# A change to a kernel

A Trainium2 kernel in Tile. Each change is traced through the code before it is run; then its result is given, and at the end why.

## The inputs

From the reference program:

~~~python
D_MODEL = 1024
BATCH = 1
SEQ = 256
DEPTH = 2
CTX_LEN = 256
GRID_W = 64
N_ADA = 9
D_FF = 2816
NORM_EPS = 1e-6
MIX_WIDTH = 512
ATTN_HEADS = 8
ATTN_KV_HEADS = 2
HEAD_DIM = 64
WINDOW = 128
ATTN_BLOCK = 128
ROPE_BASE = 10000.0
NEG_INF = -1e30
LRU_WIDTH = MIX_WIDTH
LRU_BLOCKS = 8
LRU_CONV = 4
LRU_C = 8.0
RWKV_HEADS = 8
RWKV_HEAD = 64
RWKV_WIDTH = RWKV_HEADS * RWKV_HEAD
RWKV_DECAY_RANK = 64
RWKV_A_RANK = 64
RWKV_G_RANK = 128
RWKV_LN_EPS = 64e-5
N_BRANCH = 3
ATTN_Q_COLS = ATTN_HEADS * HEAD_DIM
ATTN_KV_COLS = ATTN_KV_HEADS * HEAD_DIM
ATTN_COLS = ATTN_Q_COLS + 2 * ATTN_KV_COLS
LRU_COLS = 2 * LRU_WIDTH
RWKV_COLS = 3 * RWKV_WIDTH + 2 * RWKV_DECAY_RANK + 2 * RWKV_A_RANK + RWKV_G_RANK
GATE_COLS = N_BRANCH * D_MODEL
IN_COLS = ATTN_COLS + LRU_COLS + RWKV_COLS + GATE_COLS
kernel_name = 'hybrid_dit_gqa_rglru_rwkv7_macaron'
~~~

The reference program's inputs, by name, type and shape:

~~~text
x: float32 [1, 256, 1024]
c: float32 [1, 1024]
ctx: float32 [1, 256, 1024]
c_ctx: float32 [1024]
ada_w: float32 [2, 1024, 9216]
ada_b: float32 [2, 9216]
norm_g: float32 [2, 3, 1024]
ffn_w_gu: float32 [2, 2, 1024, 5632]
ffn_w_d: float32 [2, 2, 2816, 1024]
w_in: float32 [2, 1024, 6784]
attn_q_gain: float32 [2, 64]
attn_k_gain: float32 [2, 64]
attn_sink: float32 [2, 8]
lru_conv_w: float32 [2, 4, 512]
lru_conv_b: float32 [2, 512]
lru_gate_w: float32 [2, 2, 2, 8, 64, 64]
lru_gate_b: float32 [2, 2, 2, 512]
lru_lambda: float32 [2, 2, 512]
rwkv_mu: float32 [2, 2, 1920]
rwkv_w_up: float32 [2, 2, 64, 512]
rwkv_w0: float32 [2, 2, 512]
rwkv_a_up: float32 [2, 2, 64, 512]
rwkv_a0: float32 [2, 2, 512]
rwkv_g_up: float32 [2, 128, 512]
rwkv_k_k: float32 [2, 512]
rwkv_k_a: float32 [2, 512]
rwkv_r_k: float32 [2, 512]
rwkv_ln_g: float32 [2, 512]
rwkv_ln_b: float32 [2, 512]
branch_proj: float32 [2, 3, 512, 1024]
w_out: float32 [2, 1024, 1024]
~~~

## The kernel

This version passes the check below. Parts that the changes do not touch are left out, as marked.

~~~python
from contextlib import ExitStack
import numpy as np
import concourse.bass as bass
import concourse.tile as tile
from concourse import mybir
F32 = mybir.dt.float32
F32R = mybir.dt.float32r
I32 = mybir.dt.int32
AF = mybir.ActivationFunctionType
ALU = mybir.AluOpType
PSUM = bass.MemoryType.PSUM
P = 128
D = 1024
KD = D // P
T = 512
SEG = 256
DFF = 2816
NF = DFF // P
L = 2
CH = 64
SPILL = {2: 0, 3: 1, 10: 2, 11: 3}
RELOAD = {2: "z4", 3: "z5", 10: "z8", 11: "z9"}
NCH = T // CH
FRONT, BACK, RATE = 45.0, 50.0, (2.3, 1.9, 1.6)
E05 = float(np.exp(np.float32(-0.5)))
FIRST = 5
FF_GROUPS = ((0, 8), (8, 16), (16, 22))
R_MU, R_W0, R_A0, R_KK, R_KA, R_RK, R_LNG, R_LNB, R_CW, R_CB, R_GB, R_LAM, R_QG = (
    0, 30, 38, 46, 50, 54, 58, 62, 66, 82, 86, 102, 110)
def _host_consts():
# ... lines 31 to 56 left out
    inv = (np.float32(10000.0) ** (-np.arange(nf, dtype=f) / f(nf))).astype(f)
    row, col = (tok // 64).astype(f), (tok % 64).astype(f)
    cos, sin = np.zeros((P, SEG), f), np.zeros((P, SEG), f)
    for i in range(P):
        d = i % 64
        ang = (row if d < 32 else col) * inv[d % 16]
        cos[i] = np.cos(ang)
        sin[i] = np.sin(ang) * (-1 if d % 32 < 16 else 1)
# ... lines 65 to 72 left out
def build(tc, a, out, upto=99, dbg=None):
# ... lines 74 to 76 left out
    with es:
        cpool = es.enter_context(tc.tile_pool(name="const", bufs=1, reuse_waits="tile"))
        vec = es.enter_context(tc.tile_pool(name="vec", bufs=2, reuse_waits="tile"))
        wraw = es.enter_context(tc.tile_pool(name="wraw", bufs=3, reuse_waits="tile"))
        wspl = es.enter_context(tc.tile_pool(name="wspl", bufs=2, reuse_waits="tile"))
        hp = es.enter_context(tc.tile_pool(name="hp", bufs=1, reuse_waits="tile"))
        small = es.enter_context(tc.tile_pool(name="small", bufs=1, reuse_waits="tile"))
        mm = es.enter_context(tc.tile_pool(name="mm", bufs=2, space=PSUM))
        ax = es.enter_context(tc.tile_pool(name="ax", bufs=3, space=PSUM))
        ch = es.enter_context(tc.tile_pool(name="ch", bufs=3, space=PSUM))
        def mmt(name):
            return mm.tile([P, T], F32, tag="mm", name=name)
        def axt(name):
            return ax.tile([P, T], F32, tag="ax", name=name)
        def cht(name):
            return ch.tile([P, T], F32, tag="ch", name=name)
        ident = cpool.tile([P, P], F32, name="ident")
        ones = cpool.tile([P, P], F32, name="ones")
        nc.scalar.dma_start(out=ident, in_=a["k_ident"])
        cts = {}
        for n, sh in (("sel", [P, 5, 32]), ("selT", [P, 5, P]), ("blk", [P, P]), ("rmask", [P, 2, P]), ("smask", [P, T])):
            cts[n] = cpool.tile(sh, F32, name=n)
        sel, selT, blk, rmask, smask = (cts[n] for n in ("sel", "selT", "blk", "rmask", "smask"))
        va, vb, sk = [], [], []
        def cols(ps_name, rows, n, dst, tag, l):
            ps = axt(ps_name)
            nc.tensor.transpose(ps[:, 0:n], rows, ident[0:n, 0:n])
            c = vec.tile([P, n], F32, tag=tag, name=f"{tag}{l}")
            nc.vector.tensor_copy(c, ps[:, 0:n])
            dst.append(c)
        def vectors_a(l, pool, q):
            ra = pool.tile([96, P], F32, name=f"ra{l}")
            def load():
                q.dma_start(out=ra[0:72], in_=a["ada_b"][l].rearrange("(r c) -> r c", c=P))
                q.dma_start(out=ra[72:96], in_=a["norm_g"][l].rearrange("n (r c) -> (n r) c", c=P))
            return load, lambda: cols(f"pva{l}", ra, 96, va, "va", l)
        def vectors_b(l, pool, q):
            rb = pool.tile([112, P], F32, name=f"rb{l}")
            def load():
# ... lines 116 to 124 left out
                t = vec.tile([P, 8], F32, tag="sk", name=f"sk{l}")
# ... lines 126 to 130 left out
        def hold(name):
            held["cm"] = tc.tile_pool(name=f"wx{name}", bufs=1, side="right", reuse_waits="tile")
            held["pool"] = held["cm"].__enter__()
        def wload(src, kt=KD, slot=None):
# ... lines 135 to 138 left out
            raw = wraw.tile([P, KD * P], F32, tag="raw", name=f"wr{n}")
            nc.sync.dma_start(out=view(raw), in_=src.rearrange("(k p) c -> p k c", p=P))
            if slot is None:
                hi = wspl.tile([P, KD * P], F32R, tag="hi", name=f"wh{n}")
                lo = wspl.tile([P, KD * P], F32R, tag="lo", name=f"wl{n}")
            else:
                hi, lo = (held["pool"].tile([P, KD * P], F32R, tag=f"{t}{slot}", name=f"w{t}{n}") for t in "hl")
# ... lines 146 to 148 left out
        def gemm_steps(ps, w, xh, xl, kt, c0=0, c1=T):
            hi, lo = w
            for k in range(kt):
                for j, (wt, xt) in enumerate(((hi, xh), (hi, xl), (lo, xh))):
                    nc.tensor.matmul(ps[:, c0:c1], wt[:, k], xt(k)[:, c0:c1],
                                     start=(k == 0 and j == 0), stop=(k == kt - 1 and j == 2))
                    yield
        def gemm(*args):
            for _ in gemm_steps(*args):
                pass
        def split(hi, lo, src, eng=None):
            nc.scalar.copy(hi, src)
            nc.vector.tensor_tensor(lo, src, hi.bitcast(F32), ALU.subtract)
        def conditioning(init):
            cr = init.tile([16, P], F32, tag="crow", name="cr")
            nc.sync.dma_start(out=cr[0:8], in_=a["c_ctx"].rearrange("(r c) -> r c", c=P))
            nc.sync.dma_start(out=cr[8:16], in_=a["c"].rearrange("o (r c) -> (o r) c", c=P))
            ct = init.tile([16, P], F32, tag="crow2", name="ct")
            nc.scalar.activation(ct, cr, AF.Tanh, scale=0.5)
            nc.vector.scalar_tensor_tensor(ct, ct, 1.0, cr, ALU.add, ALU.mult)
            pc = axt("pc")
            nc.tensor.transpose(pc[:, 0:16], ct, ident[0:16, 0:16])
            nc.vector.tensor_scalar(sc, pc[:, 0:16].rearrange("p (s k) -> p k s", s=2), 0.5, None, ALU.mult)
        mT = []
        for l in range(L):
            t = vec.tile([P, 2, 72], F32, tag="mT", name=f"mT{l}")
            mT.append(t)
        def ada(l, i0, i1):
            st = {}
            def chunk(i, k):
                n = 2 * (min(i + 2, i1) - i)
                if k == 0:
                    st["ps"] = axt(f"ad{l}_{i}")
                    st["row"] = cur["ada"].tile([P, T], F32, tag="adrow", name=f"adrow{l}_{i}")
                    nc.gpsimd.memset(st["row"], 0.0)
                ps = st["ps"]
                w = cur["ada"].tile([P, 4 * T], F32, tag="adw", name=f"adw{l}_{i}_{k}", bufs=4)
                nc.sync.dma_start(out=w[:, 0:n * T], in_=a["ada_w"][l][k * P:(k + 1) * P, i * D:i * D + n * T])
                for q in range(n):
                    nc.tensor.matmul(ps[32 * q:32 * q + 2], sc[:, k], w[:, q * T:(q + 1) * T], start=(k == 0), stop=(k == KD - 1),
                                     tile_position=(0, 32 * q))
                if k == KD - 1:
                    for q in range(n):
                        nc.scalar.copy(st["row"][32 * q:32 * q + 2], ps[32 * q:32 * q + 2])
            def finish(i):
                n = 2 * (min(i + 2, i1) - i)
                pt = axt(f"adt{l}_{i}")
                for j in range(4):
                    nc.tensor.matmul(pt[:, 8 * j:8 * j + 8], st["row"][:, j * P:(j + 1) * P], pair, start=True, stop=True)
                c = slice(8 * i, 8 * i + 4 * n)
                for s in range(2):
                    nc.vector.tensor_tensor(mT[l][:, s, c].rearrange("p (q j) -> p q j", j=4),
                                            pt[:, 0:32].rearrange("p (j q s) -> p s q j", s=2, j=4)[:, s, 0:n],
                                            va[l][:, c].rearrange("p (q j) -> p q j", j=4), ALU.add)
            steps = []
            for i in range(i0, i1, 2):
                steps += [lambda i=i, k=k: chunk(i, k) for k in range(KD)] + [lambda: None] + [lambda i=i: finish(i)]
            return steps
        cur = {}
        def ada_pool(es2, name):
            cur["ada"] = es2.enter_context(tc.tile_pool(name=f"fa{name}", bufs=1, reuse_waits="tile"))
        def run_all(steps):
            for f in steps:
                f()
        def load_x(pool, x, s, t):
            xr = pool.tile([P, D], F32, tag="xr", name=f"xr{s}{t}", bufs=2)
            nc.scalar.dma_start(out=xr, in_=a["x" if s else "ctx"][0, t * P:(t + 1) * P])
            for h in range(2):
                ps = axt(f"xt{s}{t}{h}")
                for k in range(4):
                    nc.tensor.transpose(ps[:, k * P:(k + 1) * P], xr[:, (h * 4 + k) * P:(h * 4 + k + 1) * P], ident)
                c = (s * 2 + t) * P
                eng = nc.vector.tensor_copy if h else nc.scalar.copy
                eng(x[:, h * 4:h * 4 + 4, c:c + P], ps.rearrange("p (k c) -> p k c", c=P))
        def rsqrt_small(small, y, v, n):
            t = small.tile([P, n], F32, tag="nw", name="nw")
            yi = y.bitcast(I32)
            nc.vector.tensor_scalar(yi, v.bitcast(I32), 1, None, ALU.logical_shift_right)
            nc.vector.tensor_scalar(yi, yi, -1, 0x5f3759df, ALU.mult, ALU.add)
            for _ in range(3):
                nc.vector.tensor_tensor(t, y, y, ALU.mult)
                nc.vector.scalar_tensor_tensor(t, t, -0.5, v, ALU.mult, ALU.mult)
                nc.vector.scalar_tensor_tensor(y, t, 1.5, y, ALU.add, ALU.mult)
        h_hi = hp.tile([P, KD, T], F32R, name="h_hi")
        h_lo = hp.tile([P, KD, T], F32R, name="h_lo")
        def norm(l, n, pool):
            A = pool.tile([P, 2, KD], F32, tag="A", name=f"A{l}{n}")
            m = mT[l]
            def segment(s):
                nm = f"{l}{n}{s}"
                c0 = s * SEG
                cs = slice(c0, c0 + SEG)
                nt = SEG // P
                nc.vector.scalar_tensor_tensor(A[:, s], m[:, s, (3 * n + 1) * 8:(3 * n + 2) * 8], 1.0,
                                               va[l][:, 72 + n * 8:80 + n * 8], ALU.add, ALU.mult)
                ss = pool.tile([P, SEG], F32, tag="ss", name=f"ss{nm}")
                for k in range(KD):
                    if k == 0:
                        nc.scalar.square(ss, x[:, k, cs])
                    else:
                        sq = pool.tile([P, SEG], F32, tag="sq", name=f"sq{nm}{k}")
                        nc.scalar.square(sq, x[:, k, cs])
                        eng = nc.gpsimd if k < KD - 1 else nc.vector
                        eng.tensor_tensor(ss, ss, sq, ALU.add)
                pq = axt(f"pq{nm}")
                for j in range(nt):
                    nc.tensor.matmul(pq[:, j:j + 1], ss[:, j * P:(j + 1) * P], ones[:, 0:1], start=True, stop=True)
                v = pool.tile([P, nt], F32, tag="nv", name=f"nv{nm}")
                y = pool.tile([P, nt], F32, tag="ny", name=f"ny{nm}")
                nc.vector.tensor_scalar(v, pq[:, 0:nt], 1.0 / D, 1e-6, ALU.mult, ALU.add)
                rsqrt_small(pool, y, v, nt)
                dg = pool.tile([P, SEG], F32, tag="sq", name=f"dg{nm}")
                for j in range(nt):
                    nc.vector.tensor_scalar(dg[:, j * P:(j + 1) * P], ident, y[:, j:j + 1], None, ALU.mult)
                pb = axt(f"pb{nm}")
                nc.tensor.matmul(pb[:, 0:SEG], ones, dg, start=True, stop=True)
                for k in range(KD):
                    xr = pool.tile([P, SEG], F32, tag="xr", name=f"xn{nm}{k}")
                    sh = m[:, s, 3 * n * 8 + k:3 * n * 8 + k + 1]
                    nc.vector.scalar_tensor_tensor(xr, x[:, k, cs], A[:, s, k:k + 1], pb[:, 0:SEG], ALU.mult, ALU.mult)
                    nc.scalar.activation(h_hi[:, k, cs], xr, AF.Identity, bias=sh)
                    nc.vector.scalar_tensor_tensor(h_lo[:, k, cs], xr, sh, h_hi[:, k, cs].bitcast(F32), ALU.add, ALU.subtract)
            return segment
        def first_tiles(tiles):
            out = []
            for i, (src, c0, name) in enumerate(tiles):
                w = wload(src, KD, i - 2 if i > 1 else None)
                ps = cht(name) if i > 1 else mmt(name)
                gemm(ps, w, lambda k: h_hi[:, k], lambda k: h_lo[:, k], KD, SEG, T)
                out.append((ps, w))
            for (ps, w), (src, c0, name) in zip(out, tiles):
                if c0 == 0:
                    gemm(ps, w, lambda k: h_hi[:, k], lambda k: h_lo[:, k], KD, 0, SEG)
            return [ps for ps, w in out]
        def last_tiles(src, kt, xh, xl, done, nxt, name):
            ws = {}
            order = list(range(KD - 5)) + list(range(KD - 3, KD)) + [KD - 5, KD - 4]
            for k in order:
                w = ws[k] = wload(src(k), kt, k - (KD - 3) if k >= KD - 3 else None)
                ps = mmt(f"{name}{k}b")
                gemm(ps, w, xh, xl, kt, SEG, T)
                done(ps, k, 1)
            nxt(1)
            for k in [KD - 5, KD - 4] + list(range(KD - 3, KD)) + list(range(KD - 5)):
                w = ws[k] if k >= KD - 5 else wload(src(k), kt)
                ps = mmt(f"{name}{k}a")
                gemm(ps, w, xh, xl, kt, 0, SEG)
                done(ps, k, 0)
            nxt(0)
        def resid(ps, l, coef, k, s):
            cs = slice(s * SEG, (s + 1) * SEG)
            nc.vector.scalar_tensor_tensor(x[:, k, cs], ps[:, cs], coef[:, s, k:k + 1], x[:, k, cs], ALU.mult, ALU.add)
        def ffn(l, idx, c0=0, extra=(), nxt=None):
            extra = list(extra)
            due = [0.0, len(extra) / (2.0 * NF + 3 * KD - 4)]
            def fill():
                due[0] += due[1]
                while extra and due[0] >= 1:
                    extra.pop(0)()
                    due[0] -= 1
            n = 0 if idx == 0 else 2
            coef = small.tile([P, 2, KD], F32, tag="coef", name=f"cf{l}{idx}")
            wgu = lambda i, o: a["ffn_w_gu"][l, idx][:, o * DFF + i * P:o * DFF + (i + 1) * P]
            with tc.tile_pool(name=f"ff{l}{idx}", bufs=2, reuse_waits="tile") as fp, tc.tile_pool(name=f"fg{l}{idx}", bufs=10, reuse_waits="tile") as gp, \
                    ExitStack() as e2:
                if extra:
                    ada_pool(e2, f"{l}{idx}")
                pre = {}
                if c0 == 0:
                    keys = [(i, o) for i in range(3) for o in range(2)][:FIRST]
                    pre = dict(zip(keys, first_tiles([(wgu(*k), 0, f"gu{l}{idx}_{k[0]}_{k[1]}") for k in keys])))
                for (ga, gb) in FF_GROUPS:
                    gt = []
                    for i in range(ga, gb):
                        pp = []
                        for o in range(2):
                            ps = pre.pop((i, o), None)
                            if ps is None:
                                w = wload(wgu(i, o))
                                ps = mmt(f"gu{l}{idx}_{i}_{o}")
                                gemm(ps, w, lambda k: h_hi[:, k], lambda k: h_lo[:, k], KD, c0)
                            pp.append(ps)
                            fill()
                        th = fp.tile([P, T], F32, tag="th", name=f"th{i}")
                        nc.scalar.activation(th[:, c0:], pp[0][:, c0:], AF.Tanh, scale=0.5)
                        nc.vector.scalar_tensor_tensor(th[:, c0:], th[:, c0:], 1.0, pp[0][:, c0:], ALU.add, ALU.mult)
                        nc.vector.tensor_tensor(th[:, c0:], th[:, c0:], pp[1][:, c0:], ALU.mult)
                        gh = gp.tile([P, T], F32R, tag="gh", name=f"gh{i}")
                        gl = gp.tile([P, T], F32R, tag="gl", name=f"gl{i}")
                        split(gh[:, c0:], gl[:, c0:], th[:, c0:])
                        gt.append((gh, gl))
                    if ga == 0:
                        nc.vector.tensor_scalar(coef, mT[l][:, :, (3 * n + 2) * 8:(3 * n + 3) * 8], 0.25, None, ALU.mult)
                    kt = gb - ga
                    src = lambda k: a["ffn_w_d"][l, idx][ga * P:gb * P, k * P:(k + 1) * P]
                    if gb == NF and nxt:
                        run_all(extra)
                        with tc.tile_pool(name=f"nm{l}{idx}", bufs=2, reuse_waits="tile") as np_:
                            last_tiles(src, kt, lambda q: gt[q][0], lambda q: gt[q][1],
                                       lambda ps, k, s: resid(ps, l, coef, k, s), norm(*nxt, np_), f"dn{l}{idx}_{ga}_")
                        break
                    for k in range(KD):
                        w = wload(src(k), kt)
                        ps = mmt(f"dn{l}{idx}_{ga}_{k}")
                        gemm(ps, w, lambda q: gt[q][0], lambda q: gt[q][1], kt, c0)
                        for s in range(c0 // SEG, 2):
                            resid(ps, l, coef, k, s)
                        fill()
        def head_rows(ps, sq, slot, q0, first, last):
            for q in range(q0, 4):
                nc.tensor.matmul(ps[32 * q:32 * q + 32, 0:P], sel[:, slot], sq[:, q * P:(q + 1) * P],
                                 start=first(q), stop=last, tile_position=(0, 32 * q))
        def head_rsqrt(pool, tmp, tag, ps, q0, scale, c, op, name):
            p0 = 32 * q0
            vyt = tmp.tile([P, T], F32, tag=tag, name=f"hv{name}")
            v, y, t = (vyt[:, i * P:(i + 1) * P] for i in range(3))
            rsE = pool.tile([P, 4, P], F32, tag="hrs", name=f"hrs{name}", bufs=1)
            nc.gpsimd.memset(rsE, 0.0)
            nc.vector.tensor_scalar(v[p0:], ps[p0:, 0:P], scale, c, ALU.mult, op)
            yi = y[p0:].bitcast(I32)
            nc.vector.tensor_scalar(yi, v[p0:].bitcast(I32), 1, None, ALU.logical_shift_right)
            nc.vector.tensor_scalar(yi, yi, -1, 0x5f3759df, ALU.mult, ALU.add)
            for i in range(3):
# ... lines 372 to 375 left out
                else:
                    for q in range(q0, 4):
                        r = slice(32 * q, 32 * q + 32)
                        nc.vector.scalar_tensor_tensor(rsE[r, q], t[r], 1.5, y[r], ALU.add, ALU.mult)
            return rsE
        def head_bcast(rsE, slot, c0, name):
            pb = axt(f"hb{name}{slot}")
            nc.tensor.matmul(pb[:, c0:], selT[:, slot], rsE[:].rearrange("p q c -> p (q c)")[:, c0:], start=True, stop=True)
            return pb
        def win(l, ci, c0=0, pst=mmt):
            w = wload(a["w_in"][l][:, ci * P:(ci + 1) * P])
            ps = pst(f"win{l}_{ci}")
            gemm(ps, w, lambda k: h_hi[:, k], lambda k: h_lo[:, k], KD, c0)
            return ps
        def seg3(ap):
            return ap.rearrange("p (s t) -> p s t", s=2)
        def attention(l, yd, meanwhile):
# ... lines 393 to 395 left out
            with tc.tile_pool(name=f"at{l}", bufs=2, reuse_waits="tile") as ap:
                tab = {}
                for n, sh in (("cos", [P, SEG]), ("sin", [P, SEG]), ("wmask", [P, 2, P])):
                    tab[n] = ap.tile(sh, F32, tag=n, name=f"{n}{l}", bufs=1)
                    nc.scalar.dma_start(out=tab[n], in_=a["k_" + n])
                cos, sin, wmask = tab["cos"], tab["sin"], tab["wmask"]
                raw = ap.tile([P, 5, T], F32, tag="qk", name=f"qk{l}", bufs=1)
                pss = axt(f"qkss{l}")
                first = first_tiles([(a["w_in"][l][:, s * P:(s + 1) * P], qc if s < 4 else 0, f"win{l}_{s}") for s in range(5)])
                for s in range(5):
# ... lines 406 to 408 left out
                    sq = ap.tile([P, T], F32, tag="sq", name=f"qsq{l}{s}")
                    nc.scalar.square(sq[:, c0:], ps[:, c0:])
                    q0 = c0 // P
                    head_rows(pss, sq, s, q0, lambda q: s == 0 or (s == 4 and q < qs), s == 4)
                ps = win(l, 5)
                vT = ap.tile([P, T], F32, tag="vT", name=f"vT{l}", bufs=1)
# ... lines 415 to 418 left out
                vt = ap.tile([P, 4, P], F32, tag="vt", name=f"vt{l}", bufs=1)
                nc.vector.tensor_copy(vt, pv.rearrange("p (t c) -> p t c", t=4))
                rsE = head_rsqrt(ap, ap, "sq", pss, 0, 1.0 / 64, 1e-6, ALU.add, f"a{l}")
                for s in (4, 0, 1, 2, 3):
# ... lines 423 to 427 left out
                    sh = ap.tile([P, SEG], F32, tag="sh", name=f"sh{l}{s}")
# ... lines 429 to 436 left out
                ks = ap.tile([P, T], F32, tag="ks", name=f"ks{l}", bufs=1)
                nc.scalar.copy(ks[0:64], raw[64:128, 4])
                nc.vector.tensor_copy(ks[64:128], raw[0:64, 4])
                for s in ((1, 0) if full else (1,)):
                    nk = T if s else SEG
                    nkt = nk // P
                    yt = ap.tile([P, 2, T], F32, tag="yt", name=f"yt{l}{s}")
                    stage = {}
                    def scores(hd):
# ... lines 446 to 449 left out
                        mx = ap.tile([P, 8], F32, tag="mx", name=f"mx{l}{s}{hd}", bufs=3)
                        pr = ap.tile([P, 2, T], F32, tag="pr", name=f"pr{l}{s}{hd}")
# ... lines 452 to 470 left out
                    def values(hd):
                        gk = hd // 4
                        pr, mx = stage.pop(hd)
                        pT = ap.tile([P, 4, SEG], F32, tag="pT", name=f"pT{l}{s}{hd}")
# ... lines 475 to 496 left out
                    yo = ap.tile([P, 4, SEG], F32, tag="yo", name=f"yo{l}{s}", bufs=1)
# ... lines 498 to 506 left out
        def lru(l, yd):
            full = l < L - 1
            qc = 0 if full else SEG
            V = vb[l]
            with tc.tile_pool(name=f"lr{l}", bufs=2, reuse_waits="tile") as lp:
                gw = lp.tile([P, 16, P], F32, tag="gw", name=f"gw{l}", bufs=1)
# ... lines 513 to 517 left out
                sv = lp.tile([P, 8, 8], F32, tag="sv", name=f"sv{l}", bufs=1)
# ... lines 519 to 535 left out
                gb = lp.tile([P, 16], F32, tag="gb", name=f"gb{l}", bufs=1)
                nc.vector.tensor_scalar(gb, V[:, R_GB:R_GB + 16], 0.5, None, ALU.mult)
                NB = 1
                for f0 in range(0, 4, NB):
                    th = lp.tile([P, NB, 2, T], F32, tag="th", name=f"th{l}{f0}")
                    aa = lp.tile([P, NB, 2, T], F32, tag="aa", name=f"aa{l}{f0}")
                    bb = lp.tile([P, NB, 2, T], F32, tag="bb", name=f"bb{l}{f0}")
                    gl = lp.tile([P, NB, T], F32, tag="gl", name=f"gl{l}{f0}")
                    for fi in range(NB):
                        f = f0 + fi
                        ps = win(l, 6 + f, 0, cht)
                        xc = lp.tile([P, T], F32, tag="xc", name=f"xc{l}{f}", bufs=1)
# ... lines 548 to 555 left out
                        for d in range(2):
                            tg = []
                            for gi in range(2):
# ... lines 559 to 561 left out
                                t = lp.tile([P, T], F32, tag=f"tg{gi}", name=f"tg{l}{f}{d}{gi}", bufs=1)
# ... lines 563 to 571 left out
                        u, w, o = ps[:, qc:], gl[:, fi, qc:], lp.tile([P, T], F32, tag="gu", name=f"gu{l}{f}", bufs=1)
# ... lines 573 to 579 left out
                    for fi in range(NB):
                        f = f0 + fi
                        hh = []
                        for d in range(2):
                            nc.vector.scalar_tensor_tensor(bb[:, fi, d], th[:, fi, d], 0.5, bb[:, fi, d], ALU.mult, ALU.mult)
                            A, B, H = aa[:, fi, d], bb[:, fi, d], th[:, fi, d]
# ... lines 586 to 592 left out
                        y = lp.tile([P, T], F32, tag="yl", name=f"yl{l}{f}", bufs=1)
# ... lines 594 to 597 left out
        def rwkv_inputs(l, rk, tmp, z, zd):
            full = l < L - 1
            qc = 0 if full else SEG
            V = vb[l]
            mm3 = rk.tile([P, 15], F32, tag="mm3", name=f"mm3{l}")
            nc.vector.tensor_tensor(mm3, V[:, R_MU:R_MU + 15], V[:, R_MU + 15:R_MU + 30], ALU.add)
            nc.vector.tensor_scalar(mm3, mm3, -1.0, 1.0, ALU.mult, ALU.add)
            for i in (4, 5, 6, 7, 12, 13, 8, 9, 10, 11, 0, 1, 2, 3, 14):
                c0 = qc if (i < 4 or i == 14) else 0
                ps = win(l, 14 + i, c0)
                if i in SPILL:
                    t = tmp.tile([P, T], F32, tag="zs", name=f"zs{l}_{i}")
                else:
                    t = rk.tile([P, T], F32, tag=f"z{i}", name=f"z{l}_{i}")
# ... lines 612 to 621 left out
        def step_view(ap, d):
            v = seg3(ap)
            return v if d == 0 else v[:, :, ::-1]
        def rwkv(l, rk, z, zd, yd, fill, beside, before_last):
            full = l < L - 1
            qc = 0 if full else SEG
            V = vb[l]
# ... lines 629 to 631 left out
            with ExitStack() as ey:
                ex = ExitStack()
                rx = ex.enter_context(tc.tile_pool(name=f"rx{l}", bufs=1, side="right", reuse_waits="tile"))
                rt = rx
                wup, aup = (rx.tile([P, T], F32, tag=n, name=f"{n}{l}") for n in ("wup", "aup"))
                hv = rx.tile([P, 28], F32, tag="hv28", name=f"hv{l}")
                st, Y = {}, {}
                def setup():
# ... lines 640 to 651 left out
                    for f in range(4):
                        sq = rt.tile([P, T], F32, tag="km", name=f"ksq{l}{f}", bufs=1)
# ... lines 654 to 658 left out
                def outputs():
                    ry = ey.enter_context(tc.tile_pool(name=f"ry{l}", bufs=1, reuse_waits="tile"))
                    W = Y["W"] = ry.tile([P, 2, NCH, 2, 2, CH], F32, tag="W", name=f"W{l}")
                    for d in range(2):
                        nc.gpsimd.memset(W[0:64, d, :, :, 0], 0.0)
                    Y["oss"] = ry.tile([P, P], F32, tag="oss", name=f"oss{l}")
                    Y["S"] = ry.tile([P, (NCH - 1) * 2 * CH], F32, tag="S", name=f"S{l}")
                    st["pool"] = ry
                def prepare(f):
                    fc = slice(f * P, (f + 1) * P)
                    nm = f"{l}{f}"
                    for i, m in ((f, r_), (8 + f, v_)):
                        if i in SPILL:
                            m[f] = rk.tile([P, T], F32, tag=RELOAD[i], name=f"zr{l}_{i}")
# ... lines 673 to 675 left out
                    kk = rt.tile([P, T], F32, tag="kk", name=f"kk{nm}", bufs=1)
# ... lines 677 to 679 left out
                    ar = rp.tile([P, 2, NCH, P], F32, tag="ar", name=f"ar{nm}")
                    bt = rp.tile([P, 3, 2, NCH, 2, CH], F32, tag="bt", name=f"bt{nm}")
                    pc = rp.tile([P, 2, NCH], F32, tag="pc", name=f"pc{nm}")
                    if not full:
                        nc.gpsimd.memset(ar[:, :, 0:NCH // 2, 0:CH], 0.0)
                    bon = rt.tile([P, T], F32, tag="bon", name=f"bon{nm}", bufs=1)
                    for d in range(2):
# ... lines 687 to 691 left out
                        tw = rt.tile([P, T], F32, tag=f"tw{d}", name=f"tw{nm}{d}")
                        ta = rt.tile([P, T], F32, tag="ta", name=f"ta{nm}{d}", bufs=1)
# ... lines 694 to 700 left out
                        Pp = rt.tile([P, NCH, CH + 1], F32, tag="Pp", name=f"Pp{nm}{d}", bufs=1)
# ... lines 702 to 706 left out
                        km = rt.tile([P, T], F32, tag="km", name=f"km{nm}{d}", bufs=1)
# ... lines 708 to 757 left out
                def decay(f):
                    nm = f"{l}{f}"
                    ar, bt, pc = st[f]
                    bkT = bt[:, 0].rearrange("p d j h c -> p d j (h c)")
                    for d in range(2):
                        nc.gpsimd.tensor_tensor(bkT[:, d], bkT[:, d], pc[:, d, :, None].to_broadcast([P, NCH, P]), ALU.mult)
                        for j4 in range(2):
                            pk = axt(f"pk{nm}{d}{j4}")
                            for j in range(4):
                                nc.tensor.transpose(pk[:, j * P:(j + 1) * P], bkT[:, d, j4 * 4 + j], ident)
                            nc.scalar.copy(bkT[:, d, j4 * 4:j4 * 4 + 4], pk.rearrange("p (j c) -> p j c", j=4))
                            yield 1
                xz = {}
                def invert(f):
                    nm = f"{l}{f}"
                    ar, bt, pc = st[f]
                    XZ = rx.tile([P, 1184], F32, tag="XZ", name=f"XZ{nm}")
                    xz[f] = XZ
                    Tu = bt[:, 2].rearrange("p d j h c -> p (d j h) c")
                    X = XZ[0:64, 0:1024].rearrange("p (s t) -> p s t", s=32)
# ... lines 778 to 795 left out
                def invert_rest(f):
                    nm = f"{l}{f}"
                    ar, bt, pc = st[f]
                    XZ = xz[f]
                    Tu = bt[:, 2].rearrange("p d j h c -> p (d j h) c")
                    X = XZ[0:64, 0:1024].rearrange("p (s t) -> p s t", s=32)
                    Dt = XZ[:, 0:512].rearrange("p (u s) -> p u s", s=16)
                    Q = XZ[:, 512:1024].rearrange("p (u s) -> p u s", s=16)
# ... lines 804 to 825 left out
                    XZ = XZ[:, 0:1024].rearrange("p (s t) -> p s t", s=32)
# ... lines 827 to 841 left out
                def values(f):
                    nm = f"{l}{f}"
                    ar, bt, pc = st[f]
                    W = Y["W"]
# ... lines 846 to 895 left out
                def recur(f):
# ... lines 897 to 899 left out
                    S = Y["S"].rearrange("p (j d c) -> p j d c", j=NCH - 1, d=2)
# ... lines 901 to 954 left out
                def front(f):
                    if f == 0:
                        yield from setup()
                    yield from prepare(f)
                    yield from pairs(f)
                    yield from side_by_side((invert(f), 11.0), (decay(f), 4.0))
                    yield from invert_rest(f)
                def back(f):
                    yield from values(f)
                    yield from recur(f)
                def finish(fs, pool):
                    rsO = head_rsqrt(pool, pool, "hvo", Y["oss"], qc // P, 1.0 / 64, 64e-5, ALU.add, f"o{l}{fs[0]}")
                    gup = pool.tile([P, T], F32, tag="gup", name=f"gup{l}{fs[0]}")
                    nc.sync.dma_start(out=gup, in_=a["rwkv_g_up"][l])
                    yield 4
                    for f in fs:
                        pb = head_bcast(rsO, f, qc, f"o{l}")
                        oc = r_[f]
                        nc.vector.tensor_tensor(oc[:, qc:], oc[:, qc:], pb[:, qc:], ALU.mult)
                        nc.scalar.activation(oc[:, qc:], oc[:, qc:], AF.Identity, bias=col(R_LNB + f), scale=col(R_LNG + f))
                        pg = axt(f"pg{l}{f}")
                        nc.tensor.matmul(pg[:, qc:], gup[:, f * P:(f + 1) * P], sgd[:, qc:], start=True, stop=True)
                        nc.vector.tensor_tensor(oc[:, qc:], oc[:, qc:], pg[:, qc:], ALU.mult)
                        nc.sync.dma_start(out=yd[:, f, qc:], in_=oc[:, qc:])
                        yield 3
                due = [0.0]
                def run(rate, *parts):
                    for c in side_by_side(*parts):
                        due[0] += c * rate
                        fill(int(due[0]))
                        due[0] -= int(due[0])
# ... lines 986 to 993 left out
        def side_by_side(*parts):
            at = [[0.0, g, n] for g, n in parts]
            while at:
                p = min(at, key=lambda q: q[0] / q[2])
                c = next(p[1], None)
                if c is None:
                    at.remove(p)
                else:
                    p[0] += c
                    yield c / len(parts)
        def gates(l, gd):
            qc = 0 if l < L - 1 else SEG
            load = lambda i: wload(a["w_in"][l][:, (29 + i) * P:(30 + i) * P])
            w = load(0)
            for i in range(3 * KD):
                wn_ = load(i + 1) if i + 1 < 3 * KD else None
                ps = mmt(f"win{l}_{29 + i}")
                yield from gemm_steps(ps, w, lambda k: h_hi[:, k], lambda k: h_lo[:, k], KD, qc)
                t = small.tile([P, T], F32, tag="gt", name=f"gt{l}{i}")
                nc.scalar.activation(t[:, qc:], ps[:, qc:], AF.Tanh, scale=0.5)
                nc.sync.dma_start(out=gd[i // KD][:, i % KD, qc:], in_=t[:, qc:])
                w = wn_
        def branch(l, b, mp, acc, yd, gd):
            qc = 0 if l < L - 1 else SEG
            yh = mp.tile([P, 4, T], F32R, tag="yh", name=f"yh{l}{b}", bufs=2)
            yl = mp.tile([P, 4, T], F32R, tag="yl", name=f"yl{l}{b}", bufs=2)
            for f in range(4):
                yr = mp.tile([P, T], F32, tag="yr", name=f"yr{l}{b}{f}")
                nc.scalar.dma_start(out=yr[:, qc:], in_=yd[b][:, f, qc:])
                split(yh[:, f, qc:], yl[:, f, qc:], yr[:, qc:])
            def load(m):
                gt = mp.tile([P, T], F32, tag="gt", name=f"gr{l}{b}{m}", bufs=2)
                nc.scalar.dma_start(out=gt[:, qc:], in_=gd[b][:, m, qc:])
                return gt, wload(a["branch_proj"][l, b][:, m * P:(m + 1) * P], 4)
            cur = load(0)
            for m in range(KD):
                nxt = load(m + 1) if m + 1 < KD else None
                gt, w = cur
                ps = mmt(f"bp{l}{b}{m}")
                yield from gemm_steps(ps, w, lambda k: yh[:, k], lambda k: yl[:, k], 4, qc)
                if b == 0:
                    nc.vector.scalar_tensor_tensor(acc[:, m, qc:], gt[:, qc:], 1.0, ps[:, qc:], ALU.add, ALU.mult)
                else:
                    nc.vector.scalar_tensor_tensor(gt[:, qc:], gt[:, qc:], 1.0, ps[:, qc:], ALU.add, ALU.mult)
                    nc.gpsimd.tensor_tensor(acc[:, m, qc:], acc[:, m, qc:], gt[:, qc:], ALU.add)
                cur = nxt
        def project(l, acc, close, xd):
            qc = 0 if l < L - 1 else SEG
            with tc.tile_pool(name=f"mg{l}", bufs=1, reuse_waits="tile") as mp:
                ah = mp.tile([P, KD, T], F32R, tag="ah", name=f"ah{l}")
                al = mp.tile([P, KD, T], F32R, tag="al", name=f"al{l}")
                for k in range(KD):
                    split(ah[:, k, qc:], al[:, k, qc:], acc[:, k, qc:])
                close()
                coef = small.tile([P, 2, KD], F32, tag="coef", name=f"cm{l}")
                nc.vector.tensor_scalar(coef, mT[l][:, :, 40:48], 0.5, None, ALU.mult)
                nc.scalar.dma_start(out=x[:, :, qc:], in_=xd[:, :, qc:])
                src = lambda k: a["w_out"][l][:, k * P:(k + 1) * P]
                with tc.tile_pool(name=f"nm{l}m", bufs=2, reuse_waits="tile") as np_:
                    segment = norm(l, 2, np_)
                    if qc == 0:
                        last_tiles(src, KD, lambda q: ah[:, q], lambda q: al[:, q],
                                   lambda ps, k, s: resid(ps, l, coef, k, s), segment, f"wo{l}")
                    else:
                        for k in range(KD):
                            w = wload(src(k))
                            ps = mmt(f"wo{l}{k}")
                            gemm(ps, w, lambda q: ah[:, q], lambda q: al[:, q], KD, qc)
                            resid(ps, l, coef, k, 1)
                        segment(1)
        hold(0)
        xp = tc.tile_pool(name="xp0", bufs=1, reuse_waits="tile")
        x = xp.__enter__().tile([P, KD, T], F32, name="x0")
        sc = cpool.tile([P, KD, 2], F32, name="sc")
        with ExitStack() as e2:
            ada_pool(e2, "s")
            init = e2.enter_context(tc.tile_pool(name="init", bufs=1, reuse_waits="tile"))
            conditioning(init)
            la, fa = vectors_a(0, init, nc.gpsimd)
            la()
            pair = cpool.tile([P, 8], F32, name="pair")
            nc.scalar.dma_start(out=pair, in_=a["k_pair"])
            steps = ada(0, 0, 2)
            run_all(steps[:2])
            fa()
            for i in range(4):
                load_x(init, x, i // 2, i % 2)
                run_all(steps[i + 2:i + 3])
            run_all(steps[6:])
            nc.gpsimd.dma_start(out=ones, in_=a["k_ones"])
            for n in cts:
                nc.gpsimd.dma_start(out=cts[n], in_=a["k_" + n])
            segment = norm(0, 0, e2.enter_context(tc.tile_pool(name="nms", bufs=2, reuse_waits="tile")))
            segment(1)
            segment(0)
        dpool = es.enter_context(tc.tile_pool(name="dpool", bufs=2, space=bass.MemoryType.DRAM))
        late = {}
        def late_vec(f, l, i):
            if (f, l) not in late:
                late[f, l] = f(l, cur["ada"], nc.gpsimd)
            late[f, l][i]()
        vs = [[lambda f=f, l=l, i=i: late_vec(f, l, i) for f, l in ((vectors_b, 0), (vectors_a, 1), (vectors_b, 1))] for i in range(2)]
        more = ada(0, 2, 3) + ada(0, 3, 9)
        more = more[:10] + vs[0] + more[10:20] + vs[1] + more[20:]
        for l in range(L):
            qc = 0 if l < L - 1 else SEG
            ffn(l, 0, 0, more, (l, 1))
            yd = [dpool.tile([P, 4, T], F32, tag=f"yd{b}", name=f"yd{l}{b}") for b in range(3)]
            gd = [dpool.tile([P, KD, T], F32, tag=f"gd{b}", name=f"gd{l}{b}") for b in range(3)]
            zd = dpool.tile([P, 4, T], F32, tag="zd", name=f"zd{l}")
            xd = dpool.tile([P, KD, T], F32, tag="xd", name=f"xd{l}")
            nc.scalar.dma_start(out=xd[:, :, qc:], in_=x[:, :, qc:])
            xp.__exit__(None, None, None)
            with tc.tile_pool(name=f"rk{l}", bufs=1, reuse_waits="tile") as rk:
# ... lines 1108 to 1111 left out
                def fill(n):
                    while n and queue:
                        if next(queue[0], queue) is queue:
                            queue.pop(0)
                        else:
                            n -= 1
                em = ExitStack()
                acc = []
                def before_last():
                    mp = em.enter_context(tc.tile_pool(name=f"mb{l}", bufs=1, side="right", reuse_waits="tile"))
                    acc.append(mp.tile([P, KD, T], F32, tag="acc", name=f"acc{l}"))
                    queue.extend(branch(l, b, mp, acc[0], yd, gd) for b in range(2))
                    acc.append(mp)
                    return mp
                rwkv(l, rk, z, zd, yd[2], fill, (lru(l, yd[1]), 68.0), before_last)
                fill(10 ** 6)
            if dbg is not None and upto == l:
                for b in range(3):
                    nc.sync.dma_start(out=dbg["y"][b][:, :, qc:], in_=yd[b][:, :, qc:])
            xp = tc.tile_pool(name=f"xp{l + 1}", bufs=1, reuse_waits="tile")
            x = xp.__enter__().tile([P, KD, T], F32, name=f"x{l + 1}")
            queue.append(branch(l, 2, acc[1], acc[0], yd, gd))
            fill(10 ** 6)
            project(l, acc[0], lambda: (em.close(), hold(l + 1)), xd)
            if dbg is not None and upto == l:
                break
            more = ada(l + 1, 0, 9) if l + 1 < L else []
            ffn(l, 1, qc, more, (l + 1, 0) if l + 1 < L else None)
            more = []
        def store(dst, c0, nt):
            with tc.tile_pool(name="xo", bufs=2, reuse_waits="tile") as xo:
                for t in range(nt):
                    ot = xo.tile([P, D], F32, tag="ot", name=f"ot{t}")
                    for h in range(2):
                        ps = axt(f"ob{t}{h}")
                        for k in range(4):
                            nc.tensor.transpose(ps[:, k * P:(k + 1) * P], x[:, h * 4 + k, c0 + t * P:c0 + (t + 1) * P], ident)
                        eng = nc.vector.tensor_copy if h else nc.scalar.copy
                        eng(ot[:, h * 512:(h + 1) * 512], ps)
                    nc.sync.dma_start(out=dst[t * P:(t + 1) * P], in_=ot)
        if dbg is not None:
# ... lines 1153 to 1157 left out
_INS = ['x', 'c', 'ctx', 'c_ctx', 'ada_w', 'ada_b', 'norm_g', 'ffn_w_gu', 'ffn_w_d', 'w_in',
# ... lines 1159 to 1161 left out
def kernel(**inputs):
    import concourse.bacc as _bacc
    from concourse.bass_utils import run_bass_kernel_spmd as _run
    nc = _bacc.Bacc("TRN2", target_bir_lowering=False, num_devices=1)
    arrays = {n: np.ascontiguousarray(inputs[n]) for n in _INS}
    arrays.update(_host_consts())
    aps = {n: nc.dram_tensor(n, v.shape, mybir.dt.from_np(v.dtype), kind="ExternalInput").ap() for n, v in arrays.items()}
    out = nc.dram_tensor("out", (1, SEG, D), F32, kind="ExternalOutput").ap()
    with tile.TileContext(nc) as tc:
        build(tc, aps, out)
    r = _run(nc, [arrays], core_ids=[0])
    return r.results[0]["out"]
~~~

## The check

Each version is built for the chip and then run in the instruction-level simulator with its race detector on. The run must end, and the outputs must be finite and agree with the reference within bounds. A version can fail by a data race, a semaphore race, a deadlock, NaN or inf, wrong values, a read of memory that it has not written, or a refusal by the build. The simulator fills memory that was never written with NaN and refuses most reads of bytes that still belong to an earlier tile. Tile gives a tile its slot at its first write; tiles of one tag take their slots in the order in which the code first writes them, while other ready work may be reordered; a deadlock over slots is found when the kernel is built.

## Change 1, to the kernel above

~~~diff
--- before.py
+++ after.py
@@ -21,9 +21,10 @@
 SPILL = {2: 0, 3: 1, 10: 2, 11: 3}
 RELOAD = {2: "z4", 3: "z5", 10: "z8", 11: "z9"}
 NCH = T // CH
-FRONT, BACK, RATE = 45.0, 50.0, (2.3, 1.9, 1.6)
+FRONT, BACK, RATE = 45.0, 40.0, (2.6, 1.1, 2.2)
 E05 = float(np.exp(np.float32(-0.5)))
 FIRST = 5
+ADA_PART = (512, 512)
 FF_GROUPS = ((0, 8), (8, 16), (16, 22))
 R_MU, R_W0, R_A0, R_KK, R_KA, R_RK, R_LNG, R_LNB, R_CW, R_CB, R_GB, R_LAM, R_QG = (
     0, 30, 38, 46, 50, 54, 58, 62, 66, 82, 86, 102, 110)
@@ -97,6 +98,10 @@
         for n, sh in (("sel", [P, 5, 32]), ("selT", [P, 5, P]), ("blk", [P, P]), ("rmask", [P, 2, P]), ("smask", [P, T])):
             cts[n] = cpool.tile(sh, F32, name=n)
         sel, selT, blk, rmask, smask = (cts[n] for n in ("sel", "selT", "blk", "rmask", "smask"))
+        onehot = cpool.tile([P, 2, 2], F32, name="onehot")
+        nc.gpsimd.memset(onehot, 0.0)
+        for s in range(2):
+            nc.gpsimd.memset(onehot[:, s, s:s + 1], 1.0)
         va, vb, sk = [], [], []
         def cols(ps_name, rows, n, dst, tag, l):
             ps = axt(ps_name)
@@ -173,21 +178,43 @@
         for l in range(L):
             t = vec.tile([P, 2, 72], F32, tag="mT", name=f"mT{l}")
             mT.append(t)
-        def ada(l, i0, i1):
+        def ada(l, i0, i1, spread=True):
             st = {}
+            segs = lambda i: (1,) if l == L - 1 and i >= 5 else (0, 1)
             def chunk(i, k):
                 n = 2 * (min(i + 2, i1) - i)
                 if k == 0:
                     st["ps"] = axt(f"ad{l}_{i}")
-                    st["row"] = cur["ada"].tile([P, T], F32, tag="adrow", name=f"adrow{l}_{i}")
-                    nc.gpsimd.memset(st["row"], 0.0)
+                    if spread:
+                        st["acc"] = {s: cur["ada"].tile([P, 4 * T], F32, tag=f"adacc{s}", name=f"adacc{l}_{i}_{s}") for s in segs(i)}
                 ps = st["ps"]
                 w = cur["ada"].tile([P, 4 * T], F32, tag="adw", name=f"adw{l}_{i}_{k}", bufs=4)
                 nc.sync.dma_start(out=w[:, 0:n * T], in_=a["ada_w"][l][k * P:(k + 1) * P, i * D:i * D + n * T])
-                for q in range(n):
-                    nc.tensor.matmul(ps[32 * q:32 * q + 2], sc[:, k], w[:, q * T:(q + 1) * T], start=(k == 0), stop=(k == KD - 1),
-                                     tile_position=(0, 32 * q))
+                if spread:
+                    for s in segs(i):
+                        for c in range(0, n * T, ADA_PART[s]):
+                            cs = slice(c, min(c + ADA_PART[s], n * T))
+                            acc, f = st["acc"][s][:, cs], sc[:, k, s:s + 1]
+                            if s == 0 and k == 0:
+                                nc.vector.tensor_scalar(acc, w[:, cs], f, None, ALU.mult)
+                            elif s == 0:
+                                nc.vector.scalar_tensor_tensor(acc, w[:, cs], f, acc, ALU.mult, ALU.add)
+                            elif k == 0:
+                                nc.scalar.activation(acc, w[:, cs], AF.Copy, scale=f)
+                            else:
+                                nc.scalar.activation(w[:, cs], w[:, cs], AF.Copy, scale=f)
+                                nc.gpsimd.tensor_tensor(acc, acc, w[:, cs], ALU.add)
+                else:
+                    for q in range(n):
+                        nc.tensor.matmul(ps[32 * q:32 * q + 2], sc[:, k], w[:, q * T:(q + 1) * T], start=(k == 0), stop=(k == KD - 1),
+                                         tile_position=(0, 32 * q))
                 if k == KD - 1:
+                    for s in segs(i) if spread else ():
+                        for q in range(n):
+                            nc.tensor.matmul(ps[32 * q:32 * q + 2], onehot[:, s], st["acc"][s][:, q * T:(q + 1) * T],
+                                             start=(s == segs(i)[0]), stop=(s == 1), tile_position=(0, 32 * q))
+                    st["row"] = st["acc"][1][:, 0:T] if spread else cur["ada"].tile([P, T], F32, tag="adrow", name=f"adrow{l}_{i}")
+                    nc.gpsimd.memset(st["row"], 0.0)
                     for q in range(n):
                         nc.scalar.copy(st["row"][32 * q:32 * q + 2], ps[32 * q:32 * q + 2])
             def finish(i):
@@ -343,6 +370,7 @@
                     src = lambda k: a["ffn_w_d"][l, idx][ga * P:gb * P, k * P:(k + 1) * P]
                     if gb == NF and nxt:
                         run_all(extra)
+                        e2.close()
                         with tc.tile_pool(name=f"nm{l}{idx}", bufs=2, reuse_waits="tile") as np_:
                             last_tiles(src, kt, lambda q: gt[q][0], lambda q: gt[q][1],
                                        lambda ps, k, s: resid(ps, l, coef, k, s), norm(*nxt, np_), f"dn{l}{idx}_{ga}_")
@@ -1073,7 +1101,7 @@
             la()
             pair = cpool.tile([P, 8], F32, name="pair")
             nc.scalar.dma_start(out=pair, in_=a["k_pair"])
-            steps = ada(0, 0, 2)
+            steps = ada(0, 0, 2, False)
             run_all(steps[:2])
             fa()
             for i in range(4):
@@ -1135,7 +1163,7 @@
             project(l, acc[0], lambda: (em.close(), hold(l + 1)), xd)
             if dbg is not None and upto == l:
                 break
-            more = ada(l + 1, 0, 9) if l + 1 < L else []
+            more = ada(l + 1, 0, 5) + ada(l + 1, 5, 9) if l + 1 < L else []
             ffn(l, 1, qc, more, (l + 1, 0) if l + 1 < L else None)
             more = []
         def store(dst, c0, nt):
~~~

### Trace

1. Hunks in order.
 - `FRONT, BACK, RATE`: interleave weights 45/40 and (2.6, 1.1, 2.2), used only inside `rwkv`. New `ADA_PART = (512, 512)`.
 - `onehot` [P,2,2] in `cpool`: one memset of 0, then two [P,1] memsets of 1.0 on GpSimd.
 - `ada`: `spread` flag, `segs`, tags `adacc0`/`adacc1` of 8 KiB each, multiply-adds on VectorE, ScalarE and GpSimd, reduction matmuls at k = 7, `row` as a view of `adacc1`.
 - `e2.close()` before the `nm` pool in `ffn`.
 - The startup call passes `spread=False`.
 - Layer 1 splits into `ada(l + 1, 0, 5) + ada(l + 1, 5, 9)`.

2. Rates. They alter how many queue steps `fill` emits per yield. `fill` stops on an empty queue and `fill(10 ** 6)` drains the rest, so no work is lost. Could faster filling make a branch read its inputs too early? Branches 0 and 1 enter the queue only through `before_last`, branch 2 by `queue.append` after `rwkv`, and all are consumed front first. The lines that call `before_last` and build the queue are partly left out. `run` exhausts every part given to it through `side_by_side`, so the rate alone does not end a part early. Slot order on the `hi/lo` rings shifts; a waiting ring entry does not stop ready matmuls of another generator, so a cycle needs mutual slot dependence, which the printed lines do not show. This stays a residual risk.

3. `onehot`. `onehot[:, s, s:s+1]` sets column s of row-set s, so `onehot[:, 0]` is (1,0) and `onehot[:, 1]` is (0,1) on all 128 partitions. Every byte is written before the first matmul that uses it, and the tile is tracked, so PE waits for GpSimd.

4. Non-spread startup, i = 0, n = 4. The matmuls are the old ones. `adrow` is now created and zeroed at k = 7, just before the copies of rows 32q:32q+2. `finish(0)` reads the whole row after that. `steps` still has 8+1+1 = 10 entries, so the `[:2]`, `[i+2]`, `[6:]` slices hold.

5. Spread, layer 0, i = 3, n = 4. At k = 0 and s = 0, VectorE writes acc0 in four 512-wide slices; at s = 1, ScalarE writes acc1. At k = 1, VectorE reads `w` and acc0; then ScalarE rescales `w` in place and GpSimd adds it to acc1. Does the in-place scaling spoil acc0? The s loop is outer and 0 comes first, so all s = 0 reads of `w` precede the overwrite in code, and Tile records the write-after-read. At k = 7 the same happens before the matmuls. For i = 2, n = 2, columns 0:1024 are written and only q = 0, 1 are read.

6. Operands. VectorE takes two SBUF inputs starting at partition 0 and a [P,1] SBUF scalar. GpSimd touches only SBUF. `activation(..., AF.Copy, scale=f)` uses a [P,1] scale: the Trainium skill, on ScalarE, allows scale as an immediate or a per-partition pointer, and cheap functions such as copy sit in every table set. The kernel already passes `scale=col(...)` with Identity; nothing printed refuses it with Copy.

7. Reduction. For s = 0, q = 0..3 use start=True, each in its own 32-partition quadrant; for s = 1, start=False and stop=True. Does one q clear another's bits? The Trainium skill's PSUM page makes the zero region the bank times the written quadrants, so quadrants stay independent. Row s receives the sum over partitions of acc_s; the other row receives an added zero. This equals the former sum over k and p, reassociated in fp32.

8. `row = acc[1][:, 0:T]`. The memset overwrites bytes that the q = 0, s = 1 matmul reads. That matmul precedes it in code, so write-after-read orders the memset behind it. Copies from `ps` into rows 32q..32q+1 follow the memset, and `finish` reads the result. The acc tags have one slot: the next group's first write comes after `finish(i)` in the list, and `finish` needs nothing from the next group. The `ps` tile now takes its slot at k = 7 instead of k = 0, a shorter hold on the three-slot `ax` ring.

9. Layer 1. `ada(1,0,5)` gives i = 0, 2, 4 with n = 4, 4, 2; `ada(1,5,9)` gives i = 5, 7 with n = 4. That is 50 steps, as before. For i = 5, 7 `segs` is (1,): start is True at s = 1, row 0 becomes zero, and mT[1][:, 0] gets only the bias for chunks 5..8. Who reads it? `project` at l = 1 applies `resid(..., 1)` and `segment(1)`; `ffn(1, 1, SEG)` loops s from 1. The coef ops touch s = 0 with finite, unused values. Chunks 0..4 keep both segments for `norm(1,0)`, `norm(1,1)` and `ffn(1,0)`. Closed.

10. Chunk 2 timing in layer 0: 46 extras over 64 slots is 0.72 per fill; 16 fills emit 11 steps, past the tenth, `finish(2)`, before coef is read. Unchanged.

11. `e2.close()`. Pools open in order fp, gp, fa on the left side, so fa is on top. `run_all(extra)` has emitted every `finish` and `late_vec`, and `break` prevents a later `fill`. No fa tile is used afterward; `nm` tiles wait for its releases.

12. Space at the ffn(0,0) peak, bytes per partition: const 7,936 (512+512+640+2,560+512+1,024+2,048+64+32+32); vec 2,880; wraw 12,288; wspl 16,384; hp 32,768; small 2,112; right-hand held tiles 6×4,096 = 24,576; x 16,384; th 4,096; gh/gl 40,960. That is 160,384. fa: adw 32,768, acc 16,384, ra1/rb0/rb1 1,536 = 50,688. Total 211,072 against about 208 KiB (about 212,800): about 1,700 spare. With `nm` (about 6,464) on top it would exceed the limit, and the early close removes exactly that overlap. Parts of `vectors_b` are left out; its visible extra tile is in `vec` and is counted. ffn(0,1) lacks ra/rb and is smaller.

13. Weighing. No certain fault appears. The tightest points are the margin of about 1,700 bytes and the unseen slot interleaving under the new rates. The riskiest new access is zeroing `adacc1` in place after the reduction, closed by the matmuls reading it earlier in the same `chunk` under Tile's write-after-read tracking. The forecast is that it passes.

Verdict before the run: it passes the check (chance of passing: 81 in 100).

### Result

The version passed the check.

## Why change 1 passed

A near version was refused by the build:

~~~text
ValueError: I-724: Engine Pool is invalid for TensorScalarPtr instruction. Must be DVE. A scalar_tensor_tensor runs only on the Vector engine (DVE), and the compiler refuses the program. Use nc.vector.scalar_tensor_tensor
  line 352, in ffn: fill()
  line 328, in fill: extra.pop(0)()
  line 226, in <lambda>: steps += [lambda i=i, k=k: chunk(i, k) for k in range(KD)] + [lambda: None] + [lambda i=i: finish(i)]
  line 200, in chunk: eng.scalar_tensor_tensor(acc, w[:, cs], sc[:, k, s:s + 1], acc, ALU.mult, ALU.add)
~~~

From that version to this one (the hunks that bear on the fault; 3 others are left out):

~~~diff
--- before.py
+++ after.py
@@ -25,5 +25,5 @@
 E05 = float(np.exp(np.float32(-0.5)))
 FIRST = 5
-ADA_PART, ADA_POOL = (1024, 2048), True
+ADA_PART = (512, 512)
 FF_GROUPS = ((0, 8), (8, 16), (16, 22))
 R_MU, R_W0, R_A0, R_KK, R_KA, R_RK, R_LNG, R_LNB, R_CW, R_CB, R_GB, R_LAM, R_QG = (
@@ -186,17 +187,22 @@
                     st["ps"] = axt(f"ad{l}_{i}")
                     if spread:
-                        st["acc"] = [cur["ada"].tile([P, 4 * T], F32, tag=f"adacc{s}", name=f"adacc{l}_{i}_{s}") for s in range(2)]
+                        st["acc"] = {s: cur["ada"].tile([P, 4 * T], F32, tag=f"adacc{s}", name=f"adacc{l}_{i}_{s}") for s in segs(i)}
                 ps = st["ps"]
                 w = cur["ada"].tile([P, 4 * T], F32, tag="adw", name=f"adw{l}_{i}_{k}", bufs=4)
                 nc.sync.dma_start(out=w[:, 0:n * T], in_=a["ada_w"][l][k * P:(k + 1) * P, i * D:i * D + n * T])
                 if spread:
-                    for s in range(2):
+                    for s in segs(i):
                         for c in range(0, n * T, ADA_PART[s]):
-                            cs = slice(c, c + ADA_PART[s])
-                            eng, acc = (nc.vector, nc.gpsimd)[s if ADA_POOL else 0], st["acc"][s][:, cs]
-                            if k == 0:
-                                eng.tensor_scalar(acc, w[:, cs], sc[:, k, s:s + 1], None, ALU.mult)
+                            cs = slice(c, min(c + ADA_PART[s], n * T))
+                            acc, f = st["acc"][s][:, cs], sc[:, k, s:s + 1]
+                            if s == 0 and k == 0:
+                                nc.vector.tensor_scalar(acc, w[:, cs], f, None, ALU.mult)
+                            elif s == 0:
+                                nc.vector.scalar_tensor_tensor(acc, w[:, cs], f, acc, ALU.mult, ALU.add)
+                            elif k == 0:
+                                nc.scalar.activation(acc, w[:, cs], AF.Copy, scale=f)
                             else:
-                                eng.scalar_tensor_tensor(acc, w[:, cs], sc[:, k, s:s + 1], acc, ALU.mult, ALU.add)
+                                nc.scalar.activation(w[:, cs], w[:, cs], AF.Copy, scale=f)
+                                nc.gpsimd.tensor_tensor(acc, acc, w[:, cs], ALU.add)
                 else:
                     for q in range(n):
~~~

The change could most easily have broken in the s = 1 accumulation for k > 0, where a multiply and an add must be placed on engines that accept them. The fused form needs a per-partition factor plus a second tensor.

The near version set `ADA_POOL` to True and picked `nc.gpsimd` for s = 1. At k > 0 it then issued `eng.scalar_tensor_tensor(acc, w[:, cs], sc[:, k, s:s + 1], acc, ALU.mult, ALU.add)`. The builder refused it: "Engine Pool is invalid for TensorScalarPtr instruction. Must be DVE."

That rule, `scalar_tensor_tensor` on the Vector engine only, comes from the message.

This version keeps the fused operation for s = 0 on `nc.vector`. For s = 1 it splits the work: `nc.scalar.activation(w[:, cs], w[:, cs], AF.Copy, scale=f)`, then `nc.gpsimd.tensor_tensor(acc, acc, w[:, cs], ALU.add)`. The second is a plain two-tensor add in SBUF, a form that `norm` and `branch` already issue on GpSimd.

The in-place scaling of `w` is safe because the s = 0 reads come first in the code, and Tile orders the later write behind them.

The trace in hindsight. The forecast was right. Steps 5 and 6 carry the decisive place. Step 6 checks the memory GpSimd touches and the pointer scale, but does not test which engine may run `scalar_tensor_tensor`; the outcome is right with that rule unstated.

Recounted: 50 steps in layer 1, 46/64 = 0.72 giving 11 steps in 16 fills, 211,072 bytes with about 1,700 spare, and 6,464 for `nm`.

Step 2 rested on left-out lines of `rwkv` and a guess about slot cycles; step 12 on the unseen part of `vectors_b`. The build and run settle both for this version: no deadlock and enough space. They also settle `AF.Copy` with a pointer scale in the builder. Behaviour on a chip was not run.

To carry over. When a multiply-add moves from VectorE to GpSimd, check each instruction against the engines the builder accepts for it, not only the memory of its operands: here `scalar_tensor_tensor` had to stay on VectorE, while a ScalarE scaling followed by a GpSimd `tensor_tensor` add was accepted.
